# A change to a kernel

A Trainium2 kernel in Tile. Each change is traced through the code before it is run; then its result is given, and at the end why.

## The inputs

From the reference program:

~~~python
D_MODEL = 2048
BATCH = 1
SEQ = 256
DEPTH = 1
CONV_WIDTH = D_MODEL
CONV_K = 3
HEAD_DIM = 128
DILATED_PATTERNS = ((128, 1), (512, 4), (2048, 16))
N_GROUPS = 3
HEADS_PER_GROUP = 8
N_HEADS = N_GROUPS * HEADS_PER_GROUP
ATTN_WIDTH = N_HEADS * HEAD_DIM
ATTN_OUT_WIDTH = HEADS_PER_GROUP * HEAD_DIM
ROT_DIM = HEAD_DIM // 4
ROPE_THETA = 500000.0
BLOCK = 128
D_FF = 5632
FFN_CONV_K = 3
EPS = 1e-6
IN_COLS = 3 * CONV_WIDTH + 3 * ATTN_WIDTH + 2 * D_MODEL
kernel_name = "hybrid_shortconv_dilated_attn_convffn"
_drawn_inputs = setup_inputs
def setup_inputs(seed: int = 0) -> dict:
    key = jax.random.key(seed)
    ks = jax.random.split(key, 16)
    f32 = jnp.float32
    def normal(k, shape, fan_in):
        return jax.random.normal(k, shape, f32) * (fan_in ** -0.5)
    def gain(k, shape):
        return 1.0 + 0.01 * jax.random.normal(k, shape, f32)
    x = jax.random.normal(ks[0], (BATCH, SEQ, D_MODEL), f32)
    offset = jax.random.randint(ks[1], (BATCH, 1), 0, 1024, dtype=jnp.int32)
    positions = offset + jnp.arange(SEQ, dtype=jnp.int32)[None, :]
    return {
        "x": x,
        "positions": positions,
        "mix_norm": gain(ks[2], (DEPTH, D_MODEL)),
        "w_in": normal(ks[3], (DEPTH, D_MODEL, IN_COLS), D_MODEL),
        "conv_mix_w": normal(ks[4], (DEPTH, CONV_K, CONV_WIDTH), CONV_K),
        "w_conv_out": normal(ks[5], (DEPTH, CONV_WIDTH, D_MODEL), CONV_WIDTH),
        "q_norm": gain(ks[6], (DEPTH, HEAD_DIM)),
        "k_norm": gain(ks[7], (DEPTH, HEAD_DIM)),
        "w_attn_out": normal(ks[8], (DEPTH, ATTN_OUT_WIDTH, D_MODEL), ATTN_OUT_WIDTH),
        "w_merge_out": normal(ks[9], (DEPTH, D_MODEL, D_MODEL), D_MODEL),
        "ffn_norm": gain(ks[10], (DEPTH, D_MODEL)),
        "w_up": normal(ks[11], (DEPTH, D_MODEL, 2 * D_FF), D_MODEL),
        "ffn_conv_w": normal(ks[12], (DEPTH, FFN_CONV_K, 2 * D_FF), FFN_CONV_K),
        "w_down": normal(ks[13], (DEPTH, D_FF, D_MODEL), D_FF),
    }
def setup_inputs(seed=0):
    import zlib
    import numpy as np
    out = dict(_drawn_inputs(seed))
    spreads = {}
    factors = {'mix_norm': 5.826, 'q_norm': 8.0, 'k_norm': 8.0, 'ffn_norm': 8.0}
    for name, (base, spread) in spreads.items():
        noise = np.random.default_rng([zlib.crc32(name.encode()), seed]).standard_normal(out[name].shape)
        drawn = base * np.exp(spread * noise) if base else spread * noise
        out[name] = __import__('jax').numpy.asarray(drawn.astype(out[name].dtype))
    for name, factor in factors.items():
        out[name] = (out[name] * factor).astype(out[name].dtype)
    return out
~~~

## The kernel

This version passes the check below.

~~~python
import math
from contextlib import ExitStack
import numpy as np
import concourse.bass as bass
import concourse.tile as tile
from concourse import mybir
from concourse.masks import make_identity
from concourse._compat import with_exitstack
F32 = mybir.dt.float32
F32R = mybir.dt.float32r
I32 = mybir.dt.int32
AF = mybir.ActivationFunctionType
ALU = mybir.AluOpType
AX = mybir.AxisListType
P = 128
D = 2048
S = 256
NT = S // P
KT = D // P
HD = 128
SLOTS = 8
GROUPS = 3
DILATIONS = (1, 4, 16)
SPAN = 128
ATTN_W = GROUPS * SLOTS * HD
FF = 5632
CW = 512
FW = 256
NF = FW // P
ROT = 32
HALF_ROT = 16
THETA = 500000.0
EPS = 1e-6
SCALE = HD ** -0.5
NEG = -3.0e38
COL_CB, COL_CC, COL_CX = 0, D, 2 * D
COL_Q = 3 * D
COL_K = COL_Q + ATTN_W
COL_V = COL_K + ATTN_W
COL_GC = COL_V + ATTN_W
COL_GA = COL_GC + D
K4_BUFS = 24
K2_BUFS = 18
RAW_BUFS = 6
WARM = 7
SPLIT_BUFS = 3
LOAD_AHEAD = 8
SPLIT_AHEAD = 2
def _round_bits(v, bits):
    m, e = math.frexp(v)
    return math.ldexp(round(m * 2 ** bits), e - bits)
@with_exitstack
def hybrid_block(ctx: ExitStack, tc: tile.TileContext, x, positions, mix_norm, w_in, conv_mix_w,
                 w_conv_out, q_norm, k_norm, w_attn_out, w_merge_out, ffn_norm, w_up, ffn_conv_w,
                 w_down, out):
    nc = tc.nc
    PS = bass.MemoryType.PSUM
    cpool = ctx.enter_context(tc.tile_pool(name="consts", bufs=1))
    wpool = ctx.enter_context(tc.tile_pool(name="weights", bufs=1))
    kpool = ctx.enter_context(tc.tile_pool(name="work", bufs=K4_BUFS))
    spool = ctx.enter_context(tc.tile_pool(name="small", bufs=2))
    ps_mm = ctx.enter_context(tc.tile_pool(name="ps_mm", bufs=2, space=PS))
    ps_sc = ctx.enter_context(tc.tile_pool(name="ps_sc", bufs=1, space=PS))
    ps_one = ctx.enter_context(tc.tile_pool(name="ps_one", bufs=2, space=PS))
    def k4(name, dtype=F32):
        return kpool.tile([P, 4 * S], dtype, tag="k4", name=name)
    def k2(name, dtype=F32):
        return kpool.tile([P, 2 * S], dtype, tag="k2", name=name, bufs=K2_BUFS)
    def bank(name):
        return ps_one.tile([P, 512], F32, tag="one", name=name)
    chunks = []
    raws, splits = {}, {}
    issued = {"load": 0, "split": 0}
    def load_to(n):
        while issued["load"] < min(n, len(chunks)):
            i = issued["load"]
            w, r0, kc, c0, cw = chunks[i]
            raws[i] = wpool.tile([P, kc, cw], F32, tag="raw", name="raw", bufs=RAW_BUFS)
            nc.sync.dma_start(raws[i], w[r0:r0 + kc * P, c0:c0 + cw].rearrange("(k p) n -> p k n", p=P))
            issued["load"] += 1
    def split_to(n):
        while issued["split"] < min(n, len(chunks)):
            i = issued["split"]
            load_to(i + 1)
            raw = raws.pop(i)
            hi = wpool.tile(list(raw.shape), F32R, tag="whi", name="whi", bufs=SPLIT_BUFS)
            lo = wpool.tile(list(raw.shape), F32R, tag="wlo", name="wlo", bufs=SPLIT_BUFS)
            last["act"] = nc.scalar.activation(hi, raw, AF.Copy)
            last["dve"] = nc.vector.tensor_tensor(lo, raw, hi.bitcast(F32), op=ALU.subtract)
            splits[i] = (hi, lo)
            issued["split"] += 1
    last = {}
    side = []
    def after(n, fn):
        cur["n"] += 1
        side.append((cur["chunk"] + n, cur["n"], fn))
    cur = {"chunk": 0, "n": 0}
    def pump():
        while True:
            due = sorted(t for t in side if t[0] <= cur["chunk"])
            if not due:
                return
            side.remove(due[0])
            due[0][2]()
    def behind(fn):
        def run():
            with tc.issue_after(last["act"].ins), tc.issue_after(last["dve"].ins):
                fn()
        return run
    def flush_side():
        while side:
            t = min(side)
            side.remove(t)
            t[2]()
    blocks, steps = [], []
    def block(w, c0, r0, kts, mode, src, evac, name, kc=None):
        full, cw = (4, FW) if mode == "F" else (2, CW)
        kc = kc or full
        b = {"kts": kts, "mode": mode, "src": src, "evac": evac, "name": name}
        blocks.append(b)
        for k in range(0, kts, kc):
            steps.append((b, k, kc))
            chunks.append((w, r0 + k * P, kc, c0, cw))
    def interleave(n):
        half = n // 2
        for seq in (steps, chunks):
            head = seq[:n]
            seq[:n] = [head[i // 2 + (i % 2) * half] for i in range(n)]
    def run_blocks():
        for i, (b, k, kc) in enumerate(steps):
            kts, src = b["kts"], b["src"]
            if k == 0:
                b["ps"] = ps_mm.tile([P, 2, 512], F32, tag="mm", name="ps_" + b["name"])
            ps = b["ps"]
            cur["chunk"] = i
            pump()
            load_to(i + LOAD_AHEAD)
            split_to(i + SPLIT_AHEAD)
            hi, lo = splits.pop(i)
            end = k + kc >= kts
            order = [(j, m) for j in range(kc) for m in range(2)]
            if end and b is blocks[-1]:
                order.sort(key=lambda jm: jm[1])
            for j, m in order:
                kt = k + j
                xs = src(kt)
                first, last = kt == 0, kt == kts - 1
                if b["mode"] == "F":
                    w_ = slice(m * P, (m + 1) * P)
                    nc.tensor.matmul(ps[:, m, :], hi[:, j, w_], xs, start=first, stop=False)
                    nc.tensor.matmul(ps[:, m, :S], lo[:, j, w_], xs[:, :S], start=False, stop=last)
                else:
                    sh, sl = xs[:, m * P:(m + 1) * P], xs[:, S + m * P:S + (m + 1) * P]
                    nc.tensor.matmul(ps[:, m, :], sh, hi[:, j, :], start=first, stop=False)
                    nc.tensor.matmul(ps[:, m, :], sh, lo[:, j, :], start=False, stop=False)
                    nc.tensor.matmul(ps[:, m, :], sl, hi[:, j, :], start=False, stop=last)
            if end:
                b["evac"](ps)
    ident = cpool.tile([P, P], F32, name="ident")
    make_identity(nc, ident)
    ones = cpool.tile([P, P], F32, name="ones")
    nc.vector.memset(ones, 1.0)
    warm = ps_sc.tile([P, 4, S], F32, tag="sc", name="warm")
    for i in range(WARM):
        nc.tensor.matmul(warm[:, 0, :P], ones, ones, start=True, stop=True)
    x_v = x.rearrange("b (t p) d -> p (b t) d", p=P)
    def load_x(t_, c, cw):
        v = t_.rearrange("p (t n) -> p t n", t=NT)
        nc.sync.dma_start(v, x_v[:, :, c * cw:(c + 1) * cw])
        return v
    prow = cpool.tile([P, P], F32, name="prow")
    nc.scalar.dma_start(prow[0:16, :], mix_norm.rearrange("l (c p) -> (l c) p", p=P))
    fcw = cpool.tile([88, 3, P], F32, name="fcw")
    gq = cpool.tile([P, HD], F32, name="gq")
    gk = cpool.tile([P, HD], F32, name="gk")
    pos = cpool.tile([P, NT], I32, name="pos")
    cols = cpool.tile([P, 80], F32, name="cols")
    fconv = cpool.tile([P, 3, 88], F32, name="fconv")
    def first_gains():
        tp = bank("tp")
        nc.tensor.transpose(tp[:, :16], prow[0:16, :], ident[0:16, 0:16])
        return nc.vector.tensor_copy(cols[:, 0:16], tp[:, :16])
    prow2 = cpool.tile([64, P], F32, name="prow2")
    def late_params():
        nc.gpsimd.dma_start(prow2[0:16, :], ffn_norm.rearrange("l (c p) -> (l c) p", p=P))
        nc.gpsimd.dma_start(prow2[16:64, :], conv_mix_w.rearrange("l k (c p) -> (l k c) p", p=P))
        nc.gpsimd.dma_start(fcw, ffn_conv_w.rearrange("l k (c p) -> c (l k) p", p=P))
        nc.gpsimd.dma_start(gq, q_norm.to_broadcast([P, HD]))
        nc.gpsimd.dma_start(gk, k_norm.to_broadcast([P, HD]))
        nc.gpsimd.dma_start(pos, positions.rearrange("b (t p) -> p (b t)", p=P))
    def late_cols():
        tq = bank("tp")
        for k in range(3):
            nc.tensor.transpose(tq[:, k * 88:(k + 1) * 88], fcw[:, k, :], ident[0:88, 0:88])
        nc.tensor.transpose(tq[:, 264:328], prow2, ident[0:64, 0:64])
        nc.vector.tensor_copy(fconv.rearrange("p k c -> p (k c)"), tq[:, :264])
        nc.vector.tensor_copy(cols[:, 16:80], tq[:, 264:328])
    def row_squares(xs, ssq, c):
        junk = k2("junk")
        n = xs.shape[2]
        for t in range(NT):
            nc.scalar.activation(junk[:, :n], xs[:, t, :], AF.Square, accum_out=ssq[:, t, c:c + 1])
    def parts(t_):
        return t_.rearrange("p (k h s) -> p k h s", k=2, h=2)
    def transposed(xs, i, gain0, store, name):
        store[i] = k4(name, F32R)
        pv = parts(store[i])
        tp_ = bank("tp")
        for k in range(2):
            for t in range(NT):
                nc.tensor.transpose(tp_[:, k * S + t * P:k * S + (t + 1) * P],
                                    xs[:, t, k * P:(k + 1) * P], ident)
        for k in range(2):
            g = cols[:, gain0 + 2 * i + k:gain0 + 2 * i + k + 1]
            src = tp_[:, k * S:(k + 1) * S]
            h = nc.scalar.activation(pv[:, k, 0, :], src, AF.Copy, scale=g)
            l = nc.vector.scalar_tensor_tensor(pv[:, k, 1, :], src, g, pv.bitcast(F32)[:, k, 0, :],
                                               op0=ALU.mult, op1=ALU.subtract)
        return h, l
    def rms_rows(ssq, name):
        r = cpool.tile([P, NT], F32, name=name)
        rb = cpool.tile([P, S], F32, name=name + "b")
        nc.vector.tensor_reduce(r, ssq, axis=AX.X, op=ALU.add)
        nc.vector.tensor_scalar(r, r, 1.0 / D, EPS, op0=ALU.mult, op1=ALU.add)
        nc.scalar.activation(r, r, AF.Sqrt)
        nc.vector.reciprocal(r, r)
        return r, rb
    def rms_bcast(r, rb):
        dg = spool.tile([P, NT, P], F32, tag="dg", name="dg", bufs=1)
        for t in range(NT):
            nc.vector.tensor_scalar(dg[:, t, :], ident, r[:, t:t + 1], None, op0=ALU.mult)
        tp_ = bank("tp")
        nc.tensor.matmul(tp_[:, :S], ones, dg.rearrange("p t q -> p (t q)"), start=True, stop=True)
        nc.vector.tensor_copy(rb, tp_[:, :S])
    def v2(t_):
        return t_.rearrange("p (f s) -> p f s", f=NF)
    def bc(rb):
        return rb[:, None, :].to_broadcast([P, NF, S])
    def fsum(ps, name):
        a, u = k2(name + "a"), k2(name)
        nc.scalar.activation(v2(a), ps[:, :, S:], AF.Copy)
        nc.vector.tensor_tensor(v2(u), ps[:, :, :S], v2(a), op=ALU.add)
        return u
    def split2(t_, name):
        p4 = k4(name, F32R)
        pv = parts(p4)
        nc.scalar.activation(pv[:, :, 0, :], v2(t_), AF.Copy)
        nc.vector.tensor_tensor(pv[:, :, 1, :], v2(t_), pv.bitcast(F32)[:, :, 0, :], op=ALU.subtract)
        return p4
    def dwconv(u, tap, name):
        y = k2(name)
        uv, yv = v2(u), v2(y)
        for f in range(NF):
            nc.scalar.activation(yv[:, f, :], uv[:, f, :], AF.Copy, scale=tap(2, f))
            nc.vector.scalar_tensor_tensor(yv[:, f, 1:], uv[:, f, :S - 1], tap(1, f), yv[:, f, 1:],
                                           op0=ALU.mult, op1=ALU.add)
            nc.vector.scalar_tensor_tensor(yv[:, f, 2:], uv[:, f, :S - 2], tap(0, f), yv[:, f, 2:],
                                           op0=ALU.mult, op1=ALU.add)
        return y
    def src_of(store, b0=0):
        def src(kt):
            c, k = divmod(kt, 2)
            return store[b0 + c][:, k * 512:(k + 1) * 512]
        return src
    X = [None] * 8
    x_src = src_of(X)
    cy, m1 = [None] * 8, [None] * 8
    keep = {}
    def ev_cc(nb):
        def evac(ps):
            u = fsum(ps, "cc")
            def scaled():
                nc.vector.tensor_tensor(v2(u), v2(u), bc(rb1), op=ALU.mult)
                keep["cc"] = u
            after(4, scaled) if nb == 0 else scaled()
        return evac
    def ev_cx(nb):
        def evac(ps):
            u = fsum(ps, "cx")
            def convolved():
                nc.vector.tensor_tensor(v2(u), v2(u), bc(rb1), op=ALU.mult)
                nc.vector.tensor_tensor(u, u, keep.pop("cc"), op=ALU.mult)
                c = 32 + 2 * nb
                keep["y"] = dwconv(u, lambda k, f: cols[:, c + k * 16 + f:c + k * 16 + f + 1], "cy")
            after(3, convolved) if nb == 0 else convolved()
        return evac
    def ev_cb(nb):
        def evac(ps):
            z = fsum(ps, "cb")
            nc.vector.tensor_tensor(v2(z), v2(z), bc(rb1), op=ALU.mult)
            nc.vector.tensor_tensor(z, z, keep.pop("y"), op=ALU.mult)
            cy[nb] = split2(z, "conv")
        return evac
    def ev_gate(store, nb):
        def evac(ps):
            g = fsum(ps, "gate")
            nc.vector.tensor_tensor(v2(g), v2(g), bc(rb1), op=ALU.mult)
            nc.scalar.activation(g, g, AF.Sigmoid)
            store[nb] = g
        return evac
    gconv, gattn = [None] * 8, [None] * 8
    def ev_conv_out(nb):
        def evac(ps):
            m1[nb] = fsum(ps, "m1")
            nc.vector.tensor_tensor(m1[nb], m1[nb], gconv[nb], op=ALU.mult)
        return evac
    rot = {}
    def rope_tables():
        n = NT * HALF_ROT
        inv = [float(np.float32(THETA ** (-i * (2.0 / ROT)))) for i in range(HALF_ROT)]
        def t(name):
            return spool.tile([P, n], F32, tag=name, name=name, bufs=1)
        posf = cpool.tile([P, NT], F32, name="posf")
        nc.vector.tensor_copy(posf, pos)
        freq = cpool.tile([P, HALF_ROT], F32, name="freq")
        for i in range(HALF_ROT):
            nc.vector.memset(freq[:, i:i + 1], inv[i])
        ang = t("ang")
        for q in range(NT):
            nc.vector.tensor_scalar(ang[:, q * HALF_ROT:(q + 1) * HALF_ROT], freq, posf[:, q:q + 1],
                                    None, op0=ALU.mult)
        MAGIC = 1.5 * 2.0 ** 23
        TWO_PI = 2.0 * math.pi
        def nearest(dst, src, unit):
            nc.vector.tensor_scalar(dst, src, MAGIC * unit, None, op0=ALU.add)
            nc.vector.tensor_scalar(dst, dst, -MAGIC * unit, None, op0=ALU.add)
        def axpy(dst, a, c, b):
            nc.vector.scalar_tensor_tensor(dst, a, c, b, op0=ALU.mult, op1=ALU.add)
        tmp, turns, part = t("tmp"), t("turns"), t("part")
        nc.vector.memset(turns, 0.0)
        for unit in (2.0 ** 20, 2.0 ** 9):
            nearest(part, ang, unit)
            axpy(ang, part, -1.0, ang)
            nc.vector.tensor_scalar(part, part, 1.0 / unit, None, op0=ALU.mult)
            frac = math.fmod(unit / TWO_PI, 1.0)
            frac -= round(frac)
            big = round(frac * 2.0 ** 12) / 2.0 ** 12
            t2 = t("t2")
            nc.vector.tensor_scalar(t2, part, big, None, op0=ALU.mult)
            nearest(tmp, t2, 1.0)
            axpy(t2, tmp, -1.0, t2)
            axpy(t2, part, frac - big, t2)
            nc.vector.tensor_tensor(turns, turns, t2, op=ALU.add)
        c1 = _round_bits(TWO_PI, 12)
        c2 = _round_bits(TWO_PI - c1, 12)
        c3 = TWO_PI - c1 - c2
        def wrap(a):
            nc.vector.tensor_scalar(tmp, a, 1.0 / TWO_PI, None, op0=ALU.mult)
            nearest(tmp, tmp, 1.0)
            for c in (c1, c2, c3):
                axpy(a, tmp, -c, a)
        wrap(ang)
        axpy(ang, turns, TWO_PI, ang)
        wrap(ang)
        nc.vector.tensor_scalar(ang, ang, 3.1415925, -3.1415925, op0=ALU.min, op1=ALU.max)
        sin, hs = t("sin"), t("hs")
        nc.scalar.activation(sin, ang, AF.Sin)
        nc.scalar.activation(hs, ang, AF.Sin, scale=0.5)
        cosd = cpool.tile([P, NT, 2, HALF_ROT], F32, name="cosd")
        sind = cpool.tile([P, NT, 2, HALF_ROT], F32, name="sind")
        nc.vector.tensor_tensor(hs, hs, hs, op=ALU.mult)
        sv, hv = (a.rearrange("p (t i) -> p t i", t=NT) for a in (sin, hs))
        for h in range(2):
            nc.vector.tensor_scalar(cosd[:, :, h, :], hv, -2.0, 1.0, op0=ALU.mult, op1=ALU.add)
            nc.vector.tensor_scalar(sind[:, :, h, :], sv, (-1.0, 1.0)[h], None, op0=ALU.mult)
        rot["cos"], rot["sin"] = cosd, sind
    masks = []
    def make_masks():
        for t in range(NT):
            n = (t + 1) * P
            m = cpool.tile([P, GROUPS, n], F32, name=f"mask{t}")
            d = spool.tile([P, n], I32, tag="maskd", name="maskd", bufs=1)
            nc.gpsimd.iota(d, pattern=[[-1, n]], base=t * P, channel_multiplier=1)
            for g, dil in enumerate(DILATIONS):
                if dil == 1:
                    nc.gpsimd.memset(m[:, g, :], 0.0)
                    nc.gpsimd.affine_select(m[:, g, :], m[:, g, :], pattern=[[1, n]], base=SPAN - t * P,
                                            channel_multiplier=-1, compare_op=ALU.is_ge, fill=NEG)
                else:
                    e = spool.tile([P, n], I32, tag="maske", name="maske", bufs=1)
                    nc.vector.tensor_scalar(e, d, dil - 1, None, op0=ALU.bitwise_and)
                    nc.vector.tensor_scalar(m[:, g, :], e, 0.0, NEG, op0=ALU.not_equal, op1=ALU.mult)
                nc.gpsimd.affine_select(m[:, g, :], m[:, g, :], pattern=[[-1, n]], base=t * P,
                                        channel_multiplier=1, compare_op=ALU.is_ge, fill=NEG)
            masks.append(m)
    qT, kT, vS = {}, {}, {}
    att = [None] * 4
    def ev_qk(store, gain, g, name):
        def evac(ps):
            qs = k4(name + "s").rearrange("p (t n) -> p t n", t=NT)
            for t in range(NT):
                nc.scalar.activation(qs[:, t, :], ps[:, t, :], AF.Copy, scale=r1[:, t:t + 1])
            store[g] = k4(name + "T").rearrange("p (h s) -> p h s", h=4)
            def normed(t):
                q = qs[:, t, :]
                sq = k2(name + "q")
                nc.scalar.activation(sq, q, AF.Square)
                rs = spool.tile([P, 4], F32, tag="rs", name="rs")
                nc.vector.tensor_reduce(rs, sq.rearrange("p (h d) -> p h d", d=HD), axis=AX.X, op=ALU.add)
                nc.vector.tensor_scalar(rs, rs, 1.0 / HD, EPS, op0=ALU.mult, op1=ALU.add)
                nc.scalar.activation(rs, rs, AF.Sqrt)
                nc.vector.reciprocal(rs, rs)
                qh = q.rearrange("p (h d) -> p h d", d=HD)
                nc.vector.tensor_tensor(qh, qh, rs[:, :, None].to_broadcast([P, 4, HD]), op=ALU.mult)
                nc.vector.tensor_tensor(qh, qh, gain[:, None, :].to_broadcast([P, 4, HD]), op=ALU.mult)
                sv = sq[:, :4 * ROT].rearrange("p (h d) -> p h d", d=ROT)
                av = sq[:, 256:256 + 4 * ROT].rearrange("p (h d) -> p h d", d=ROT)
                cb = rot["cos"][:, t].rearrange("p a i -> p (a i)")[:, None, :].to_broadcast([P, 4, ROT])
                for a, b in ((0, 1), (1, 0)):
                    sb = rot["sin"][:, t, a, :][:, None, :].to_broadcast([P, 4, HALF_ROT])
                    nc.vector.tensor_tensor(sv[:, :, a * HALF_ROT:(a + 1) * HALF_ROT],
                                            qh[:, :, b * HALF_ROT:(b + 1) * HALF_ROT], sb, op=ALU.mult)
                nc.vector.tensor_tensor(av, qh[:, :, :ROT], cb, op=ALU.mult)
                nc.vector.tensor_tensor(qh[:, :, :ROT], av, sv, op=ALU.add)
            def turned(t):
                tp_ = bank("tp")
                for h in range(4):
                    nc.tensor.transpose(tp_[:, h * P:(h + 1) * P], qs[:, t, h * HD:(h + 1) * HD], ident)
                nc.scalar.copy(store[g][:, :, t * P:(t + 1) * P], tp_.rearrange("p (h s) -> p h s", h=4))
            for t in range(NT):
                after(1 + t, lambda t=t: normed(t))
                after(5 + t, lambda t=t: turned(t))
        return evac
    def ev_v(g):
        def evac(ps):
            vS[g] = k4("v").rearrange("p (t n) -> p t n", t=NT)
            for t in range(NT):
                nc.scalar.activation(vS[g][:, t, :], ps[:, t, :], AF.Copy, scale=r1[:, t:t + 1])
        return evac
    def attend(half, s, t, ctxt):
        n = (t + 1) * P
        blocks_ = [(g, kb) for g in range(GROUPS) for kb in range(t + 1)]
        nb = len(blocks_)
        def scores():
            if s % 2 == 0 and t == 0:
                att[half * 2 + s // 2] = k4("att", F32R)
            sc = ps_sc.tile([P, 4, S], F32, tag="sc", name="sc")
            for g in range(GROUPS):
                nc.tensor.matmul(sc[:, g, :n], qT[g][:, s, t * P:(t + 1) * P], kT[g][:, s, :n],
                                 start=True, stop=True)
            sm = spool.tile([P, GROUPS, n], F32, tag=f"sm{t}", name="sm", bufs=1)
            mx = spool.tile([P, 4], F32, tag="mx", name="mx")
            nc.vector.tensor_tensor(sm, sc[:, :GROUPS, :n], masks[t], op=ALU.add)
            nc.vector.tensor_reduce(mx[:, 0:1], sm, axis=AX.XY, op=ALU.max)
            nc.vector.tensor_scalar(mx[:, 1:2], mx[:, 0:1], -SCALE, None, op0=ALU.mult)
            nc.scalar.activation(sm, sm, AF.Exp, bias=mx[:, 1:2], scale=SCALE, accum_out=mx[:, 2:3])
            nc.vector.reciprocal(mx[:, 3:4], mx[:, 2:3])
            nc.vector.tensor_scalar(sm, sm, mx[:, 3:4], None, op0=ALU.mult)
            ctxt["sm"] = sm
        def turned():
            sm = ctxt["sm"]
            pT = spool.tile([P, nb, P], F32, tag=f"pT{t}", name="pT", bufs=1)
            for b0 in range(0, nb, 3):
                tp_ = bank("tp")
                for i, (g, kb) in enumerate(blocks_[b0:b0 + 3]):
                    nc.tensor.transpose(tp_[:, i * P:(i + 1) * P], sm[:, g, kb * P:(kb + 1) * P], ident)
                eng = nc.vector.tensor_copy if b0 else nc.scalar.copy
                eng(pT[:, b0:b0 + 3, :].rearrange("p b q -> p (b q)"), tp_[:, :3 * P])
            ctxt["pT"] = pT
        def values():
            pT, pv = ctxt["pT"], bank("pv")
            for i, (g, kb) in enumerate(blocks_):
                nc.tensor.matmul(pv[:, :P], vS[g][:, kb, s * HD:(s + 1) * HD], pT[:, i, :],
                                 start=i == 0, stop=i == nb - 1)
            av = parts(att[half * 2 + s // 2])
            o = slice(t * P, (t + 1) * P)
            nc.scalar.activation(av[:, s % 2, 0, o], pv[:, :P], AF.Copy)
            nc.vector.tensor_tensor(av[:, s % 2, 1, o], pv[:, :P], av.bitcast(F32)[:, s % 2, 0, o],
                                    op=ALU.subtract)
        return scores, turned, values
    def ev_attention(half, evac0):
        def evac(ps):
            evac0(ps)
            n = KT // 2 - 2
            for s in range(4):
                for t in range(NT):
                    for d, fn in zip((0, 3, 6), attend(half, s, t, {})):
                        after(n + d, fn)
                    n += 1 + t
        return evac
    mg = [None] * 8
    def ev_attn_out(nb):
        def evac(ps):
            z = fsum(ps, "mz")
            nc.vector.tensor_tensor(z, z, gattn[nb], op=ALU.mult)
            nc.vector.tensor_tensor(z, z, m1[nb], op=ALU.add)
            mg[nb] = split2(z, "mg")
        return evac
    x2, H2 = [None] * 4, [None] * 8
    ssq2 = cpool.tile([P, NT, 4], F32, name="ssq2")
    norm2 = {}
    def ev_merge(nb):
        def evac(ps):
            x2[nb] = load_x(k4("x2"), nb, CW)
            nc.vector.tensor_tensor(x2[nb], ps, x2[nb], op=ALU.add)
            for half in range(2):
                after(half, lambda half=half: transposed(x2[nb][:, :, half * 2 * P:(half + 1) * 2 * P],
                                                         2 * nb + half, 16, H2, "h2"))
            row_squares(x2[nb], ssq2, nb)
            if nb == 3:
                norm2["r"], norm2["rb"] = rms_rows(ssq2, "r2")
                after(3, lambda: rms_bcast(norm2["r"], norm2["rb"]))
        return evac
    act = {}
    def ev_up(b, is_val):
        def evac(ps):
            u = fsum(ps, "up")
            nc.vector.tensor_tensor(v2(u), v2(u), bc(norm2["rb"]), op=ALU.mult)
            c = b * 2 + (44 if is_val else 0)
            y = dwconv(u, lambda k, f: fconv[:, k, c + f:c + f + 1], "upc")
            if is_val:
                nc.vector.tensor_tensor(y, y, keep.pop("silu"), op=ALU.mult)
                act[b] = split2(y, "act")
            else:
                nc.scalar.activation(y, y, AF.Silu)
                keep["silu"] = y
        return evac
    out_v = out.rearrange("b (t p) d -> p (b t) d", p=P)
    def ev_down(nb, last):
        def evac(ps):
            if not last:
                nc.vector.tensor_tensor(x2[nb], ps, x2[nb], op=ALU.add)
                return
            for t in range(NT):
                nc.vector.tensor_tensor(x2[nb][:, t], ps[:, t], x2[nb][:, t], op=ALU.add)
                nc.sync.dma_start(out_v[:, t, nb * CW:(nb + 1) * CW], x2[nb][:, t])
        return evac
    W_in, W_co, W_ao, W_mo, W_up, W_dn = (w[0] for w in (w_in, w_conv_out, w_attn_out, w_merge_out, w_up, w_down))
    for nb in range(8):
        block(W_in, COL_CC + nb * FW, 0, KT, "F", x_src, ev_cc(nb), "cc", 4 if nb else 2)
        block(W_in, COL_CX + nb * FW, 0, KT, "F", x_src, ev_cx(nb), "cx", 4 if nb else 2)
        block(W_in, COL_CB + nb * FW, 0, KT, "F", x_src, ev_cb(nb), "cb")
    cy_src = src_of(cy)
    for nb in range(8):
        block(W_in, COL_GC + nb * FW, 0, KT, "F", x_src, ev_gate(gconv, nb), "gc")
        block(W_co, nb * FW, 0, KT, "F", cy_src, ev_conv_out(nb), "co")
    for half in range(2):
        for g in range(GROUPS):
            c = (g * SLOTS + half * 4) * HD
            block(W_in, COL_Q + c, 0, KT, "T", x_src, ev_qk(qT, gq, g, "q"), "q")
            block(W_in, COL_K + c, 0, KT, "T", x_src, ev_qk(kT, gk, g, "k"), "k")
        for g in range(GROUPS):
            c = (g * SLOTS + half * 4) * HD
            ev = ev_v(g)
            if g == GROUPS - 2:
                ev = ev_attention(half, ev)
            block(W_in, COL_V + c, 0, KT, "T", x_src, ev, "v")
        for nb in range(4 * half, 4 * half + 4):
            block(W_in, COL_GA + nb * FW, 0, KT, "F", x_src, ev_gate(gattn, nb), "ga")
    at_src = src_of(att)
    for nb in range(8):
        block(W_ao, nb * FW, 0, SLOTS, "F", at_src, ev_attn_out(nb), "ao")
    m_src = src_of(mg)
    for nb in range(4):
        block(W_mo, nb * CW, 0, KT, "T", m_src, ev_merge(nb), "mo")
    h_src = src_of(H2)
    NB = FF // FW
    for b0, b1 in ((0, NB // 2), (NB // 2, NB)):
        for b in range(b0, b1):
            block(W_up, b * FW, 0, KT, "F", h_src, ev_up(b, False), "ug")
            block(W_up, FF + b * FW, 0, KT, "F", h_src, ev_up(b, True), "uv")
        a_src = src_of(act, b0)
        for nb in range(4):
            block(W_dn, nb * CW, b0 * FW, 2 * (b1 - b0), "T", a_src, ev_down(nb, b1 == NB), "dn")
    interleave(2 * KT // 2)
    ssq1 = cpool.tile([P, NT, 8], F32, name="ssq1")
    xt = []
    for i in range(8):
        xt.append(load_x(k2("x"), i, FW))
        if i < 3:
            load_to(2 * i + 2)
    r1 = rb1 = None
    def rms_first():
        nonlocal r1, rb1
        r1, rb1 = rms_rows(ssq1, "r1")
    with tc.issue_after(first_gains().ins):
        split_to(1)
    h0, l0 = transposed(xt[0], 0, 0, X, "xT")
    with tc.issue_after(h0.ins), tc.issue_after(l0.ins):
        split_to(2)
    for i in range(8):
        if i:
            after(2 * i - 1, lambda i=i: transposed(xt[i], i, 0, X, "xT"))
        after(2 * i + 2, behind(lambda i=i: row_squares(xt[i], ssq1, i)))
    after(6, behind(late_params))
    after(16, rms_first)
    after(18, lambda: rms_bcast(r1, rb1))
    after(18, late_cols)
    after(40, behind(rope_tables))
    after(50, behind(make_masks))
    run_blocks()
    flush_side()
_INS = ["x", "positions", "mix_norm", "w_in", "conv_mix_w", "w_conv_out", "q_norm", "k_norm",
        "w_attn_out", "w_merge_out", "ffn_norm", "w_up", "ffn_conv_w", "w_down"]
def kernel(**inputs):
    import concourse.bacc as _bacc
    from concourse.bass_utils import run_bass_kernel_spmd as _run
    nc = _bacc.Bacc("TRN2", target_bir_lowering=False, num_devices=1)
    arrays, args = {}, []
    for name in _INS:
        a = np.ascontiguousarray(inputs[name])
        arrays[f"in_{name}"] = a
        args.append(nc.dram_tensor(f"in_{name}", a.shape, mybir.dt.from_np(a.dtype), kind="ExternalInput").ap())
    o = nc.dram_tensor("out_0", (1, S, D), F32, kind="ExternalOutput").ap()
    with tile.TileContext(nc) as tc:
        hybrid_block(tc, *args, o)
    r = _run(nc, [arrays], core_ids=[0])
    return r.results[0]["out_0"]
~~~

## The check

Each version is built for the chip and then run in the instruction-level simulator with its race detector on. The run must end, and the outputs must be finite and agree with the reference within bounds. A version can fail by a data race, a semaphore race, a deadlock, NaN or inf, wrong values, a read of memory that it has not written, or a refusal by the build. The simulator fills memory that was never written with NaN and refuses most reads of bytes that still belong to an earlier tile. Tile gives a tile its slot at its first write; tiles of one tag take their slots in the order in which the code first writes them, while other ready work may be reordered; a deadlock over slots is found when the kernel is built.

## Change 1, to the kernel above

~~~diff
--- before.py
+++ after.py
@@ -41,11 +41,11 @@
 COL_GA = COL_GC + D
 K4_BUFS = 24
 K2_BUFS = 18
-RAW_BUFS = 6
+RAW_BUFS = 4
 WARM = 7
-SPLIT_BUFS = 3
+SPLIT_BUFS = 4
 LOAD_AHEAD = 8
-SPLIT_AHEAD = 2
+SPLIT_AHEAD = 3
 def _round_bits(v, bits):
     m, e = math.frexp(v)
     return math.ldexp(round(m * 2 ** bits), e - bits)
@@ -126,6 +126,7 @@
         for seq in (steps, chunks):
             head = seq[:n]
             seq[:n] = [head[i // 2 + (i % 2) * half] for i in range(n)]
+            seq[n - 3], seq[n - 2] = seq[n - 2], seq[n - 3]
     def run_blocks():
         for i, (b, k, kc) in enumerate(steps):
             kts, src = b["kts"], b["src"]
@@ -168,9 +169,11 @@
         v = t_.rearrange("p (t n) -> p t n", t=NT)
         nc.sync.dma_start(v, x_v[:, :, c * cw:(c + 1) * cw])
         return v
-    prow = cpool.tile([P, P], F32, name="prow")
+    prow, fcw_t = k2("prow"), k2("fcw")
+    prow2 = prow[0:64, 2 * P:3 * P]
+    prow = prow[:, :P]
     nc.scalar.dma_start(prow[0:16, :], mix_norm.rearrange("l (c p) -> (l c) p", p=P))
-    fcw = cpool.tile([88, 3, P], F32, name="fcw")
+    fcw = fcw_t[0:88, :3 * P].rearrange("c (k p) -> c k p", k=3)
     gq = cpool.tile([P, HD], F32, name="gq")
     gk = cpool.tile([P, HD], F32, name="gk")
     pos = cpool.tile([P, NT], I32, name="pos")
@@ -180,7 +183,6 @@
         tp = bank("tp")
         nc.tensor.transpose(tp[:, :16], prow[0:16, :], ident[0:16, 0:16])
         return nc.vector.tensor_copy(cols[:, 0:16], tp[:, :16])
-    prow2 = cpool.tile([64, P], F32, name="prow2")
     def late_params():
         nc.gpsimd.dma_start(prow2[0:16, :], ffn_norm.rearrange("l (c p) -> (l c) p", p=P))
         nc.gpsimd.dma_start(prow2[16:64, :], conv_mix_w.rearrange("l k (c p) -> (l k c) p", p=P))
@@ -580,7 +582,7 @@
         split_to(2)
     for i in range(8):
         if i:
-            after(2 * i - 1, lambda i=i: transposed(xt[i], i, 0, X, "xT"))
+            after(min(2 * i - 1, 12), lambda i=i: transposed(xt[i], i, 0, X, "xT"))
         after(2 * i + 2, behind(lambda i=i: row_squares(xt[i], ssq1, i)))
     after(6, behind(late_params))
     after(16, rms_first)
~~~

### Trace

1. The hunks, in order.
- Constants: tag "raw" goes from 6 to 4 slots, tags "whi" and "wlo" from 3 to 4, and `split_to` runs 3 chunks ahead instead of 2. `LOAD_AHEAD` stays 8.
- `interleave`: with n = 16, entries 13 and 14 of `steps` and `chunks` are swapped.
- `prow` and `fcw_t` become tiles of tag "k2" (18 slots, [128, 512] fp32). `prow2` is columns 256:384 of the `prow` tile on partitions 0:64, `prow` is columns 0:128, and `fcw` is columns 0:384 of `fcw_t` on 88 partitions.
- The cpool tile `prow2` is removed.
- `transposed(xt[i], ...)` is due at chunk `min(2i-1, 12)`. Only i = 7 moves, from 13 to 12.

2. Space. A chunk is [128, 4, 256] or [128, 2, 512] fp32, which is 4 KiB per partition. Before: 6×4 + 2×3×4 = 48 KiB. After: 4×4 + 2×4×4 = 48 KiB. The cpool loses 512 + 1536 + 512 bytes. The total shrinks and PSUM is untouched.

3. The swap. `2 * KT // 2` = 16. Blocks cc0 and cx0 have kc = 2, so each has 8 steps. After the interleave, position 2j is cc k=2j and position 2j+1 is cx k=2j. Positions 12 to 15 were cc12, cx12, cc14, cx14 and are now cc12, cc14, cx12, cx14. Both lists swap inside one loop, so each step keeps its weight chunk. Each block keeps rising k, so `first` (kt 0) and `last` (kt 15) still bound its group. The two blocks hold separate "mm" tiles, which are the 2 slots.

4. Does chunk 13 find `X[7]`? It now reads kt 14 and 15, which are `store[7]`. The write is due at chunk 12, and `pump()` runs ahead of that chunk's matmuls. `X[6]` is due at 11 and is read at 12 and 14. The fifth hunk covers the moved read.

5. Callbacks hung on the cc0 evacuation. It now runs at chunk 13, so `after(4, scaled)` is due at 17 instead of 18. The cx0 evacuation stays at 15, so `convolved` is due at 18. `rms_first` is due at 16 and `rms_bcast` at 18. In the passing version `scaled` was due at 18 with a later sequence number than `rms_bcast`, so it was traced after it.

6. Pumps by hand.
- Chunk 16: `row_squares` for i = 7 (due 16, registered first), then `rms_first`. This writes `r` and creates `rb = cpool.tile([P, S], F32, ...)` without writing it.
- Chunk 17: `scaled` runs `nc.vector.tensor_tensor(v2(u), v2(u), bc(rb1), op=ALU.mult)`. `rb1` is a tile by now, so tracing does not raise on None.
- Chunk 18: `rms_bcast` issues `nc.vector.tensor_copy(rb, tp_[:, :S])`, the only write of `rb1`.

7. Does the pump reach 17 before 18? The block cb0 has kc = 4 and occupies steps 16 to 19, so `cur["chunk"]` takes every value. At 17 the filter `t[0] <= cur["chunk"]` admits `scaled` and excludes `rms_bcast`. The read of `rb1` is therefore traced one chunk before its first write.

8. Can the schedule repair the order? Dependencies follow the order of tracing. The multiply has no earlier writer of `rb1` to wait on, and the later copy is a write after that read. Both are VectorE instructions, and the Trainium skill, "PSUM — Partial Sum Buffer", states that the VectorE queue is strict FIFO. Nothing makes the multiply wait for the copy. It reads 128 × 256 fp32 values that no instruction has written. What the builder does with a tile that is read before it has a slot is not among the printed lines, so the finding rests on the read itself.

9. Consequence. The simulator either refuses that read or supplies NaN. NaN would pass into `keep["cc"]`, then `convolved`, `cy[0]`, every "co" block and the output. The uninitialised read comes first in either case.

10. The new "k2" views. `prow[0:16, :]` is written by the scalar-queue DMA before `first_gains` reads it. `prow2` rows 0:16 and 16:64 are written by `late_params` at chunk 6, and `late_cols` reads all 64 rows at 18. `fcw` [88, 3, 128] is written at 6 and read at 18. All are fp32 SBUF operands starting at partition 0, with dim 0 stepping one row. The DMAs do no cast. The columns of `prow` and `prow2` are disjoint, and unwritten columns are never read.

11. Slots of "k2". At the start the live tiles are `prow` plus 8 `xt`, which is 9. Each `junk` is written and freed, and `xt[i]` is freed after its transposes and `row_squares` at 2i+2. `fcw_t` adds one tile from chunk 6. Around chunk 15 the live tiles are `prow`, `fcw_t`, `xt[6..7]`, `junk` and the four `fsum` tiles, about 9. The two parameter tiles are released after chunk 18, long before the gate phase, where `m1`, `gattn` and `gconv` fill the tag. The count stays under 18.

12. Slots of "whi" and "wlo". At step i, `split_to(i + 3)` has split chunks up to i+2, so 3 are live against 4 slots. Split i+2 needs the slot of chunk i−2, whose matmuls were traced earlier. The last steps are bounded by `min(n, len(chunks))`.

13. Slots of "raw", 4 against loads traced 7 ahead. Load j needs the slot of load j−4, which is freed by split j−4.
- Start: the sync queue holds x0, L0, L1, x1, L2, L3, x2, L4, L5, x3…x7. L4 needs split 0 and L5 needs split 1. Those splits need only L0, L1, `first_gains` and the transposes of x0, none of which sit behind L4.
- Middle: in the merge phase `load_x` for x2 follows loads up to i+7. L(i+7) needs split i+3, traced at step i+1, which is after the VectorE add `tensor_tensor(x2[nb], ps, x2[nb])` that needs the x load. In the passing version L(i+7) needed split i+1, already traced by step i. A cycle forms only if the x load must stay behind L(i+7) and the split behind the add. The x load has tag "k4" and may be placed earlier as ready work, so this is at most a possible deadlock.
- End: the output DMAs of the last "dn" blocks wait on adds that need no later load.

14. Weighing. The read of `rb1` in `scaled` at chunk 17, ahead of its only write at chunk 18, follows from trace order alone and holds on every schedule. The slot cycle of step 13 is only a possible one and ranks below it. A refusal at build time for a tile read before any write cannot be shown from the printed lines. The forecast is a failure at the first "cc" scaling, by a read of memory never written.

Verdict before the run: it reads memory that it has not written, or goes out of bounds (chance of passing: 4 in 100).

### Result

The version read memory that it had not written, or went out of bounds.

~~~text
RuntimeError: Attempt to read data for sbuf tensor r1b_488 (id: 105) accessed memory that's uninitialized
~~~

## Trying a fix

Steps 5 to 7 found this fault. The refused tensor `r1b_488` is `rb1`, named "r1" plus "b". `scaled` reads it at chunk 17, before `rms_bcast` at 18. A repair must trace `scaled` later; delaying that callback alone keeps the swap and the other due times.

~~~diff
--- before.py
+++ after.py
@@ -275,5 +275,5 @@
                 nc.vector.tensor_tensor(v2(u), v2(u), bc(rb1), op=ALU.mult)
                 keep["cc"] = u
-            after(4, scaled) if nb == 0 else scaled()
+            after(5, scaled) if nb == 0 else scaled()
         return evac
     def ev_cx(nb):
~~~

The cc0 evacuation at chunk 13 now makes `scaled` due at 18. Its sequence number is above those of `rms_bcast` and `late_cols` and below that of `convolved`, so `rb1` is written first and `keep["cc"]` exists when popped. No slot or byte is added. The remaining risk is the 4-slot "raw" tag behind `load_x` in the merge phase; that load can likely be placed as ready work, so a pass is expected. Chance of passing: 88 in 100.

The patched version passed the check.

The run confirms that `after(5, scaled)` ends the refused read and that the check met no second fault behind it; the patched version was not run on a chip. The patch cures the fault and keeps every hunk of the change. It gives up one chunk of earliness for `scaled`. A repair need not trace `scaled` later, as was said before the run: making `rms_bcast` due at 17 would likewise put the write first, but that is untested, and no run tested the remaining hunks alone.

## Why change 1 failed

The deciding rule comes from the code: `pump()` runs callbacks by due chunk, then by registration number. In the original kernel the cc0 evacuation at chunk 14 made `scaled` due at 14 + 4 = 18, and its later number put it behind `rms_bcast`. That tie was its only protection.

A chip would be harmed too (not run): stale SBUF bytes would scale `keep["cc"]` and pass through `cy[0]` to the output.

The trace in hindsight. Steps 5 to 7 decided it, and they hold. Three side claims are false, and none touches the verdict. Step 2 misses that the first 16 chunks are [128, 2, 256], 2 KiB per partition; its totals hold, because a tag's slots are sized to its largest tile. Step 10 has every operand start at partition 0, but the DMA into `prow2[16:64, :]` starts at partition 16, as it did before the change. Step 11 says that the "k2" count stays under 18, but at the first "ao" evacuation 8 `m1`, 8 `gattn` and the two `fsum` tiles fill all 18 slots.

The results settle three doubts. The builder accepts a tile read before its first write (steps 8 and 14). The simulator refuses the read rather than supplying NaN (step 9). The possible "raw" slot cycle of step 13 stopped neither version: both were built, and the patched version ran to its end.

Step 8 left the builder's behaviour open as unprinted. The middle case of step 13 rested on a guess that the scheduler may place the x load earlier. The count of about 9 live tiles in step 11 was an estimate.

To carry over. When a change reorders steps in a kernel whose callbacks are deferred by a relative count such as `after(4, ...)`, recompute the due chunk of each callback hung on a moved step. Compare it, ties included, with the chunk at which each tile it reads is first written.
